# A change to a kernel

A Trainium2 kernel in raw Bass. Each change is traced through the code before it is run; then its result is given, and at the end why.

## The inputs

From the reference program:

~~~python
D_MODEL = 1024
BATCH = 1
SEQ = 256
DEPTH = 2
GRID_W = 64
ROPE_THETA = 10000.0
NORM_EPS = 1e-6
Q_BLOCK = 128
GDN_HEADS = 4
GDN_DK = 128
GDN_DV = 128
GDN_CONV = 5
GDN_CHUNK = 64
DIFF_HEADS = 4
DIFF_DQK = 64
DIFF_DV = 2 * DIFF_DQK
GQA_HEADS = 8
GQA_KV = 2
GQA_DH = 64
N_BRANCH = 3
GDN_W = GDN_HEADS * GDN_DV
DIFF_W = DIFF_HEADS * DIFF_DV
GQA_W = GQA_HEADS * GQA_DH
GDN_QKV = GDN_HEADS * (2 * GDN_DK + GDN_DV)
IN_SIZES = (
    GDN_QKV,
    GDN_W,
    2 * GDN_HEADS,
    2 * GDN_HEADS,
    DIFF_HEADS * 2 * DIFF_DQK,
    DIFF_HEADS * 2 * DIFF_DQK,
    DIFF_W,
    GQA_HEADS * GQA_DH,
    GQA_KV * GQA_DH,
    GQA_KV * GQA_DH,
    N_BRANCH * D_MODEL,
)
IN_COLS = sum(IN_SIZES)
N_GROUPS = 4
EXPERTS_PER_GROUP = 8
N_EXPERTS = N_GROUPS * EXPERTS_PER_GROUP
TOPK = 2
EXPERT_FF = 512
MOE_BLOCK = 256
kernel_name = 'hybrid_gdn_diff_axialgqa_hiermoe_encoder'
~~~

The reference program's inputs, by name, type and shape:

~~~text
x: float32 [1, 256, 1024]
attn_norm_w: float32 [2, 1024]
w_in: float32 [2, 1024, 7440]
gdn_conv_w: float32 [2, 5, 1536]
gdn_a_log: float32 [2, 2, 4]
gdn_dt_bias: float32 [2, 2, 4]
gdn_norm_w: float32 [2, 128]
diff_lambda: float32 [2, 4, 64]
diff_norm_w: float32 [2, 128]
gqa_q_norm_w: float32 [2, 64]
gqa_k_norm_w: float32 [2, 64]
w_branch_a: float32 [2, 512, 1024]
w_branch_b: float32 [2, 512, 1024]
w_branch_c: float32 [2, 512, 1024]
w_out: float32 [2, 1024, 1024]
ffn_norm_w: float32 [2, 1024]
router_group_w: float32 [2, 1024, 4]
router_group_b: float32 [2, 4]
router_expert_w: float32 [2, 1024, 32]
router_expert_b: float32 [2, 32]
expert_w_gate: float32 [2, 32, 1024, 512]
expert_w_up: float32 [2, 32, 1024, 512]
expert_w_down: float32 [2, 32, 512, 1024]
final_norm_w: float32 [1024]
~~~

## The kernel

This version passes the check below. Parts that the changes do not touch are left out, as marked.

~~~python
import concourse.bass as bass
from concourse import mybir
from contextlib import ExitStack
import math
F32 = mybir.dt.float32
F32R = mybir.dt.float32r
BF16 = mybir.dt.bfloat16
I32 = mybir.dt.int32
ALU = mybir.AluOpType
ACT = mybir.ActivationFunctionType
AX = mybir.AxisListType
P = 128
D_MODEL = 1024
SEQ = 256
NT = SEQ // P
KC = D_MODEL // P
EPS = 1e-6
HEADS = 4
DH = 128
TAPS = 5
N_EXPERTS = 32
# ... lines 22 to 27 left out
SETS = 3
JOBS = 48
LEVELS = 5
SCALE = 64 ** -0.5
C_Q, C_Z, C_BA, C_DQ, C_DK, C_DV, C_CQ, C_CKV, C_GATE = 0, 1536, 2048, 2064, 2576, 3088, 3600, 4112, 4368
RING = 6
UNITS = 5
U_CQ, U_CKV, U_DQ, U_DK, U_DV, U_GQ, U_GK, U_GV, U_Z = range(9)
ORDER = (2, 1, 0)
# ... lines 37 to 42 stand in the diff
K_SAME = K_LEVEL + 2 * (LEVELS - 1) * 64
K_UNIT = K_SAME + HEADS
K_COSD = K_UNIT + 32
K_SIND, K_COSG, K_SING = K_COSD + 128, K_COSD + 256, K_COSD + 384
K_IOTA = K_COSD + 512
K_LAM = K_IOTA + SEQ
K_THR = K_LAM + 4
K_HALF = K_THR + 8
K_INDEX = K_HALF + 16
K_ALL = K_INDEX + 1
def shape_constants():
# ... lines 54 to 62 left out
    part, row = np.arange(P) // 32, np.arange(P) % 32
    cols = np.arange(32)
    c[:, K_SAME:K_SAME + HEADS] = part[:, None] == np.arange(HEADS)
    c[:, K_UNIT:K_UNIT + 32] = row[:, None] == cols
    for d in range(2):
        for n in range(LEVELS):
# ... lines 69 to 74 left out
            else:
                pair = (row[:, None] // (2 * s) == first // (2 * s)) & second[:, None]
                m = (part[:, None] == np.arange(HEADS))[:, :, None] & pair[:, None, :]
                at = K_LEVEL + (d * (LEVELS - 1) + n - 1) * 64
# ... lines 79 to 82 left out
        cos, sin = np.cos(ang), np.sin(ang)
# ... lines 84 to 87 left out
    cc, sc = rope(pos % 64, 32)
    for at, t in ((K_COSD, cd), (K_SIND, sd), (K_COSG, np.concatenate([cr, cc], 1)), (K_SING, np.concatenate([sr, sc], 1))):
# ... lines 90 to 100 left out
def encoder_trunk(nc, x, attn_norm_w, w_in, gdn_conv_w, gdn_a_log, gdn_dt_bias, gdn_norm_w, diff_lambda, diff_norm_w,
# ... lines 102 to 104 left out
    depth = w_in.shape[0]
    top = ExitStack()
    start_of = {}
    def sb(name, cols, dt=F32):
        start_of[name] = (nc.sbuf_base + 31) // 32 * 32
        return top.enter_context(nc.sbuf_tensor(name, [P, cols], dt))
    def rounded(name, tensor, at, *dims):
        t = nc.alloc_sbuf_tensor_at(name, [P, math.prod(dims)], F32R, offset=start_of[tensor] + 4 * at)
        return view(t, 0, *dims)
    ring = sb("ring", RING * 4096)
    x_sb = sb("x_sb", NT * D_MODEL)
    hT = sb("hT", KC * SEQ)
# ... lines 117 to 119 left out
    cst = sb("cst", K_ALL)
    arena = sb("arena", 16160)
# ... lines 122 to 124 left out
    ps = [top.enter_context(nc.psum_tensor(f"ps{i}", [P, 512], F32)) for i in range(8)]
    def view(t, at, *dims):
        n = math.prod(dims)
        v = t[:, at:at + n]
        if len(dims) == 1:
            return v
        names = "abcd"[:len(dims)]
        return v.rearrange(f"p ({' '.join(names)}) -> p {' '.join(names)}", **dict(zip(names, dims)))
    ident = cst[:, K_IDENT:K_IDENT + P]
# ... lines 134 to 137 left out
        at = K_LEVEL + (direction * (LEVELS - 1) + n - 1) * 64
# ... lines 139 to 142 left out
    X = view(x_sb, 0, NT, D_MODEL)
    HT = view(hT, 0, KC, SEQ)
# ... lines 145 to 151 left out
    columns_in = param(TAPS * 12 + 2 * KC)
    convw, g_attn, g_router = columns_in[:, 0:60], columns_in[:, 60:68], columns_in[:, 68:76]
# ... lines 154 to 160 left out
    wba = param(KC, 16)
    convrows = param(128)
# ... lines 163 to 168 left out
    ss, rstd = tiny(NT), tiny(NT)
# ... lines 170 to 172 left out
    bar = tiny(NT, 16)
# ... lines 174 to 176 left out
    hss, hrs = tiny(16), tiny(16)
# ... lines 178 to 205 left out
    dv = view(arena, 2048, NT, 512)
    cqT = view(arena, 3072, HEADS, SEQ)
    ckT = view(arena, 4096, 2, SEQ)
    cv = view(arena, 4608, NT, 128)
    squares, gqa_tmp = view(arena, 6912, 2, 512), view(arena, 7936, 512)
# ... lines 211 to 220 left out
    QT, KT = view(arena, 8960, HEADS, SEQ), view(arena, 9984, HEADS, SEQ)
# ... lines 222 to 239 left out
    SPARE = (RING - 1) * 4096
    zs = view(ring, SPARE + 2048, NT, 512)
    sig = view(arena, 4096, 4, 512)
    HT_hi, HT_lo = rounded("hT_high", "ring", SPARE, KC, SEQ), rounded("hT_low", "hT", 0, KC, SEQ)
    w_hi = rounded("w_high", "arena", 8704, 4, 512)
    early_w_hi = rounded("early_w_high", "ring", SPARE + 2048, 4, 512)
    mergedT_hi, mergedT_lo = rounded("merged_high", "hT", 0, KC, SEQ), rounded("merged_low", "arena", 0, KC, SEQ)
# ... lines 247 to 252 stand in the diff
    merged = view(arena, 13088, NT, D_MODEL)
    ysq, ysq_a = view(arena, 11040, 1024), view(arena, 6656, 1024)
# ... lines 255 to 257 left out
    xg = view(arena, 576, KC, CAP)
    sg, hid, hidT = view(arena, 832, P), view(arena, 960, P), view(arena, 1088, 4, CAP)
# ... lines 260 to 266 stand in the diff
        return ring[:, (u % UNITS) * 4096:(u % UNITS + 1) * 4096]
    def expert_slot(n):
        return ring[:, n * 4096:(n + 1) * 4096] if n < RING else view(arena, 3872 + (n - RING) * 4096, 4096)
    def unit8(u):
        return slot(u).rearrange("p (c n) -> p c n", c=8)
    def bcast(ap, shape):
        return ap.broadcast_to(shape)
    names = {}
    def sem(name):
        if name not in names:
            names[name] = top.enter_context(nc.semaphore(name))
        return names[name]
    def sem_again(name, old):
        names[name] = sem(old)
        return names[name]
    landed = [sem(f"unit_landed{n}") for n in range(UNITS)]
    used_at = {}
    (m_sel, m_gathered, m_rows, m_turned, m_xg, m_tw, m_selwT, m_gu, m_sg, m_hid, m_hid_turned, m_hidT, m_down, m_y,
     m_end, m_scattered, m_chain, m_jobs, m_jobs_turned) = (
        sem("m_" + n) for n in ("selected", "gathered", "rows_copied", "rows_turned", "xg", "selw_turned", "selwT", "gate_up", "silu",
# ... lines 287 to 295 left out
    p_columns, p_early, p_late = sem("column_params_landed"), sem("early_params_landed"), sem("late_params_landed")
    def units_of(n):
        return len(range(n, N_FIXED, UNITS))
    def unit_landed(eng, l, u):
        eng.wait_ge(landed[u % UNITS], 16 * (l * units_of(u % UNITS) + u // UNITS + 1))
    def load_unit(sp, l, u):
        if u >= UNITS:
            sp.wait_ge(*used_at[u - UNITS])
        cols = {U_DQ: C_DQ, U_DK: C_DK, U_DV: C_DV, U_CQ: C_CQ, U_GQ: C_Q, U_GK: C_Q + 512, U_GV: C_Q + 1024, U_Z: C_Z}
# ... lines 305 to 307 left out
        if u in U_BRANCH:
            w = (w_branch_a, w_branch_b, w_branch_c)[ORDER[U_BRANCH.index(u)]]
            src = w[l:l + 1].rearrange("o (c p) n -> p (o c) n", p=P)
            dst = slot(u).rearrange("p (c n) -> p c n", c=4)
        elif u == U_CKV:
            src = w_in[l:l + 1, :, C_CKV:C_CKV + 256].rearrange("o (c p) n -> p (o c) n", c=KC)
            dst = unit8(u)[:, :, 0:256]
        elif u >= U_OUT:
            n = u - U_OUT
            src = w_out[l:l + 1, :, n * 512:(n + 1) * 512].rearrange("o (c p) n -> p (o c) n", c=KC)
            dst = unit8(u)
# ... lines 319 to 324 stand in the diff
    def load_early(sp, l):
        one = slice(l, l + 1)
        for dst, src in (
            (convrows[0:60], gdn_conv_w[one].rearrange("o k (c p) -> (o k c) p", p=P)),
            (convrows[60:68], attn_norm_w[one].rearrange("o (c p) -> (o c) p", p=P)),
            (convrows[68:76], ffn_norm_w[one].rearrange("o (c p) -> (o c) p", p=P)),
        ):
            sp.dma_start(dst, src).then_inc(p_columns, 16)
    def load_more(sp, l):
        one = slice(l, l + 1)
        for dst, src in (
            (qn_w, gqa_q_norm_w[one].broadcast_to([P, 64])),
            (kn_w, gqa_k_norm_w[one].broadcast_to([P, 64])),
            (wba, w_in[one, :, C_BA:C_BA + 16].rearrange("o (c p) n -> p (o c) n", c=KC)),
        ):
            sp.dma_start(dst, src).then_inc(p_early, 16)
    def load_decay(sp, l):
        one = slice(l, l + 1)
        for dst, src in (
            (g_ffns[l % 2], ffn_norm_w[one].rearrange("o (p c) -> p (o c)", c=KC)),
            (dt_bias, gdn_dt_bias[one].rearrange("o d h -> o (d h)").broadcast_to([P, 8])),
            (a_log, gdn_a_log[one].rearrange("o d h -> o (d h)").broadcast_to([P, 8])),
            (lamv_flat, diff_lambda[one].rearrange("o k d -> o (k d)").broadcast_to([P, 256])),
        ):
# ... lines 349 to 351 left out
        for dst, src in (
            (n_gdn, gdn_norm_w[one].rearrange("o p -> p o")),
            (n_diff, diff_norm_w[one].rearrange("o p -> p o")),
            (rw[:, :, 0:N_GROUPS], router_group_w[one].rearrange("o (c p) n -> p (o c) n", c=KC)),
            (rw[:, :, 8:ROUTER], router_expert_w[one].rearrange("o (c p) n -> p (o c) n", c=KC)),
            (rb[:, 0:N_GROUPS], router_group_b[one].broadcast_to([P, N_GROUPS])),
# ... lines 358 to 360 left out
    def load_expert(sp, l, e, n):
# ... lines 362 to 364 left out
        else:
            w = expert_w_down.rearrange("l e (p c) d -> (l e) p c d", c=4)
            dst = expert_slot(n).rearrange("p (o c d) -> p o c d", o=1, c=4)
        src = w[bass.ds(l * N_EXPERTS + e, 1)].rearrange("o p c f -> p o c f")
# ... lines 369 to 373 left out
    def load_tenth(sp, l, half):
        w = expert_w_gate.rearrange("l e (p c) f -> (l e) p c f", c=KC)
        src = w[bass.ds(l * N_EXPERTS + SETS, 1)].rearrange("o p c f -> p o c f")
        dst = tenth[:, :].rearrange("p (o c f) -> p o c f", o=1, c=KC)
        part = slice(4 * half, 4 * half + 4)
        sp.dma_start(dst[:, :, part], src[:, :, part]).then_inc(m_land[3 * SETS], 16)
    def chain(eng, s):
        count = [0]
        def link(ins):
            count[0] += 1
            ins.then_inc(s, 1)
            eng.wait_ge(s, count[0])
# ... lines 386 to 394 left out
    def roots(pool, asked, given, args):
        for n, a in enumerate(args):
            pool.wait_ge(asked, n + 1)
            half = cst[:, K_HALF:K_HALF + math.prod(a.shape[1:])]
            if len(a.shape) == 3:
                half = half.rearrange("p (t h) -> p t h", t=a.shape[1])
# ... lines 401 to 428 stand in the diff
    def x_ready(eng, l):
# ... lines 430 to 443 stand in the diff
                load_unit(sp, l, u)
            load_decay(sp, l)
        for u in range(UNITS, UNITS + 5):
            load_unit(sp, l, u)
# ... lines 448 to 470 stand in the diff
                pe.wait_ge(b_out, i - 1)
            for j in range(2 if items[i][0] == U_CKV else HEADS):
                ins = pe.transpose(ps[4 + i % 2][:, j * P:(j + 1) * P], rope_b[:, i % 2, j * P:(j + 1) * P], ident)
            ins.then_inc(b_turned, 1)
        for q, (u, c, cols) in enumerate(chunks_b):
            n = q // KC
# ... lines 477 to 483 stand in the diff
                bank, tok = ps[(2 * n + t) % 4][:, 0:cols], slice(t * P, (t + 1) * P)
                pe.matmul(bank, HT_hi[:, c, tok], w, start=(c == 0), stop=False)
                pe.matmul(bank, HT_hi[:, c, tok], w_low, start=False, stop=False)
# ... lines 487 to 498 stand in the diff
            if c == KC - 1 and n >= 2:
# ... lines 500 to 514 stand in the diff
            nh = 2 if u == U_CKV else HEADS
# ... lines 516 to 551 stand in the diff
            if c == 3:
                for t in range(NT):
# ... lines 554 to 557 left out
                        heads_out(2 * (n - 2) + t)
        for t in range(NT):
# ... lines 560 to 572 stand in the diff
            ra, rb_ = rope_a[:, i % 2], rope_b[:, i % 2]
            if u in (U_DQ, U_DK):
                cos = cst[:, K_COSD + t * 64:K_COSD + (t + 1) * 64]
                sin = cst[:, K_SIND + t * 64:K_SIND + (t + 1) * 64]
# ... lines 577 to 586 stand in the diff
                nh = 8 if u == U_CQ else 2
                w = qn_w if u == U_CQ else kn_w
                cos = cst[:, K_COSG + t * 64:K_COSG + (t + 1) * 64]
                sin = cst[:, K_SING + t * 64:K_SING + (t + 1) * 64]
# ... lines 591 to 600 stand in the diff
                tmp = gqa_tmp[:, 0:nh * 64]
                sin4 = sin.rearrange("p (g a d) -> p g a d", a=2, d=16)
                for a in range(2):
                    for g in range(2):
                        ins = v.tensor_tensor(tmp.rearrange("p (h g a d) -> p h g a d", g=2, a=2, d=16)[:, :, g, a],
                                        qw.rearrange("p (h g a d) -> p h g a d", g=2, a=2, d=16)[:, :, g, 1 - a],
                                        bcast(sin4[:, g, a].unsqueeze(1), [P, nh, 16]), ALU.mult)
                link(ins)
                link(v.tensor_tensor(qw.rearrange("p (h d) -> p h d", d=64), qw.rearrange("p (h d) -> p h d", d=64),
                                     bcast(cos.unsqueeze(1), [P, nh, 64]), ALU.mult))
                link(v.tensor_tensor(tmp, tmp, qw, ALU.add))
                got()
                if u == U_CQ:
                    v.tensor_tensor(rb_.rearrange("p (h d) -> p h d", d=64), tmp.rearrange("p (h d) -> p h d", d=64),
                                    bcast(hrs[:, 0:8].unsqueeze(2), [P, 8, 64]), ALU.mult).then_inc(b_rope, 1)
                else:
                    for a in range(2):
                        ins = v.tensor_tensor(rb_[:, 0:256].rearrange("p (h a d) -> p h a d", a=2, d=64)[:, :, a],
# ... lines 619 to 687 stand in the diff
            project_sync(sp, 0)
        @block.tensor
        def _(pe):
            project_tensor(pe, 0)
        @block.scalar
        def _(act):
# ... lines 694 to 699 stand in the diff
            project_pool(pool, 0)
    for l in range(depth):
        g_ffn = g_ffns[l % 2]
        c_score, c_max, c_exp, c_prob = sem("c_scores"), sem("c_max"), sem("c_exp"), sem("c_probs")
        c_turned, c_pT, c_pv, c_y, c_chain = (sem("c_" + n) for n in ("turned", "probsT", "pv", "y", "chain"))
        d_fill, d_empty, d_conv, d_silu, d_sq, d_norm = (sem("d_" + n) for n in ("fill", "empty", "conv", "silu", "squares", "norm"))
        d_asked, d_root = sem("d_root_asked"), sem("d_root")
        g_dve, g_act = sem("g_dve"), sem("g_act")
        STEPS = 8
        first_fill = [s if s < 4 else 4 + 2 * (s - 4) for s in range(STEPS + 1)]
        pieces = [[("proj", 0, 0), ("proj", 0, 1)], [("proj", 1, 0), ("proj", 1, 1)], [("proj", 2, 0), ("tok", 0, 0), ("tok", 0, 1)],
                  [("proj", 2, 1), ("tok", 1, 0), ("tok", 1, 1)], [], [], [("back", 0, 0), ("back", 0, 1)],
                  [("back", 1, 0), ("back", 1, 1), ("tok", 2, 0), ("tok", 2, 1)]]
        LATE = 6
# ... lines 714 to 720 stand in the diff
        f_asked, f_root = sem("f_root_asked"), sem("f_root")
        streamed = [u for u in range(U_Z, U_OUT)]
# ... lines 723 to 725 left out
        used_at.update({u: (f_used, q + 1) for u, q in ended.items()})
        def chunk(u, j, low=False):
            at = (j % 4) * 1024 + j // 4 * 512 if u in U_BRANCH else j * 512
            return (w_lo[u % UNITS] if low else slot(u))[:, at:at + 512]
# ... lines 730 to 733 left out
        e_gc, e_gcc, e_gr, e_kk, e_d, e_e, e_m = (sem("e_" + n) for n in ("gc", "gc_copied", "gc_rows", "kk", "diff", "exp", "masked"))
        tok = (qtok, ktok, vtok)
        used_at.update({U_GQ + g: (d_fill, filled("proj", g)) for g in range(3)})
        with nc.Block() as block:
# ... lines 738 to 837 left out
            def _(act):
# ... lines 839 to 846 left out
                def exps(s):
# ... lines 848 to 850 left out
                    for m in range(2):
                        for t in range(NT):
                            ins = act.activation(probs[:, s % 2, m, t], ps[2 * (s % 2) + m][:, t * SEQ:(t + 1) * SEQ], ACT.Exp,
                                                 bias=nmx[:, s % 2, 2 * m + t:2 * m + t + 1], scale=SCALE,
                                                 accum_out=rsum[:, s % 2, 2 * m + t:2 * m + t + 1])
                    ins.then_inc(c_exp, 1)
                def empty(kind, g, w):
                    f = fills_at[kind, g, w]
                    act.wait_ge(d_fill, f + 1)
                    bank = ps[6 + f % 2]
                    if kind == "proj":
                        if g == 2 and w == 0:
                            act.wait_ge(d_conv, 2)
                        dst, src = pad[:, g % 2, 2 * w:2 * w + 2, 2:2 + SEQ], bank[:, :].rearrange("p (h t) -> p h t", h=2)
                    elif kind == "tok":
                        dst, src = tok[g][:, w], bank[:, :].rearrange("p (h d) -> p h d", h=HEADS)
                    else:
                        if g == 0 and w == 0:
                            act.wait_ge(d_conv, 6)
                        dst, src = (QT, KT)[g][:, :, w * P:(w + 1) * P], bank[:, :].rearrange("p (h t) -> p h t", h=HEADS)
                    act.activation(dst, src, ACT.Copy).then_inc(d_empty, 1)
# ... lines 872 to 874 left out
                def square(g):
                    act.wait_ge(d_empty, filled("tok", g))
                    act.activation(conv_flat[:, g % 2], tok[g].rearrange("p t h d -> p (t h d)"),
                                   ACT.Square).then_inc(d_sq, 1)
                def emptied(pieces):
                    for piece in pieces:
                        empty(*piece)
                        if piece in (("tok", 0, 1), ("tok", 1, 1)):
# ... lines 883 to 888 stand in the diff
                    if s in (1, 2):
                        silu(s - 1)
                    for m in range(1 if s < 4 else 2):
# ... lines 892 to 895 left out
                        act.activation(probsT[:, f % 2].rearrange("p k q -> p (k q)"), ps[4][:, :], ACT.Copy).then_inc(c_pT, 1)
# ... lines 897 to 903 left out
            def _(v):
# ... lines 905 to 987 left out
                for s in range(STEPS):
# ... lines 989 to 998 left out
                    else:
                        v.wait_ge(c_prob, s + 1)
                        for m in range(2):
                            h = 2 * (s - 4) + m
                            ins = v.tensor_tensor(yc[:, :, h * 64:(h + 1) * 64],
                                                  ps[5][:, 0:256].rearrange("p (t m e) -> p t m e", t=NT, m=2)[:, :, m],
                                                  bcast(rinv[:, b, 2 * m:2 * m + 2].unsqueeze(2), [P, NT, 64]), ALU.mult)
# ... lines 1006 to 1008 left out
            @block.gpsimd
            def _(pool):
# ... lines 1011 to 1016 stand in the diff
        e_lt, e_y, e_ym, e_z, e_xa, e_chain = (sem("e_" + n) for n in ("lt", "y", "ym", "z", "updated", "chain"))
        e_u, e_v, e_kd, e_s, e_sc, e_ks, e_r, e_o, e_small, e_int = (
            sem("e_" + n) for n in ("u", "v", "kd", "s", "s_copied", "ks", "r", "o", "small", "qk_masked"))
        e_t, e_xt, e_lta, e_d_act, e_xb, e_xb_dve, e_di, e_di_act, e_di_pool = (
            sem("e_" + n) for n in ("inverse_turned", "dt", "jobs", "lt_packed_vector", "x_spread", "x_spread_vector", "blocks_vector", "blocks_act", "blocks_pool"))
        e_y6, e_ym6, e_ym6_act, e_t6, e_dt, e_dt_act, e_z6 = (
            sem("e_" + n) for n in ("y_last", "ym_last", "ym_last_act", "last_turned", "dt_vector", "dt_act", "z_last"))
        e_zero, e_lto = sem("e_zeroed"), sem("e_lt_off_blocks")
# ... lines 1025 to 1479 left out
                def high(y):
                    n = ORDER.index(y)
                    act.wait_ge(f_t, n + 1)
                    for j in range(2):
                        ins = act.activation(yT_hi[y][:, 2 * j:2 * j + 2].rearrange("p h t -> p (h t)"), yT_banks[y][j][:, :],
                                             ACT.Copy, scale=gains[y])
                    ins.then_inc(f_yh, 1)
# ... lines 1487 to 1525 left out
                def low(y):
                    n = ORDER.index(y)
                    v.wait_ge(f_yh, n + 1)
                    for j in range(2):
                        part = slice(2 * j, 2 * j + 2)
                        ins = v.scalar_tensor_tensor(yT_lo[y][:, part].rearrange("p h t -> p (h t)"), yT_banks[y][j][:, :], gains[y],
                                                     yT_hi[y][:, part].rearrange("p h t -> p (h t)"), ALU.mult, ALU.subtract)
                    ins.then_inc(f_yl, 1)
# ... lines 1534 to 1612 left out
        def jobs(eng, body, apart=0):
# ... lines 1614 to 1629 left out
        with nc.Block() as block:
# ... lines 1631 to 1692 left out
                def turn_x(n):
                    for t in range(NT):
                        pe.wait_ge(h_x, 2 * n + t + 1)
                        for c in range(4):
                            ins = pe.transpose(ps[2 * n + c // 2][:, (c % 2) * SEQ + t * P:(c % 2) * SEQ + (t + 1) * P],
                                               X[:, t, n * 512 + c * P:n * 512 + (c + 1) * P], ident)
                            if t == NT - 1 and c % 2:
                                ins.then_inc(h_xt, 1)
# ... lines 1701 to 1826 left out
            def _(act):
# ... lines 1828 to 1844 left out
                act.activation(junk[:, 0], X[:, 0], ACT.Square, accum_out=ss[:, 0:1]).then_inc(h_sq, 1)
                xT_out(1)
                act.wait_ge(h_r, 1)
                act.activation(routed, ps[4][:, 0:SEQ], ACT.Copy).then_inc(h_rt, 1)
                act.wait_ge(h_root, 1)
                act.wait_ge(h_x, 4)
                for t in range(NT):
                    act.activation(XN[:, t].rearrange("p (c f) -> p c f", c=KC), X[:, t].rearrange("p (f c) -> p c f", c=KC), ACT.Copy,
                                   scale=rstd[:, t:t + 1]).then_inc(h_xn, 1)
# ... lines 1854 to 1859 left out
                def job(J, i, k, r):
# ... lines 1861 to 1863 left out
                    act.activation(hidT.rearrange("p c s -> p (c s)"), bank_c[:, 0:P], ACT.Copy).then_inc(m_hidT, 1)
                    act.wait_ge(m_down, J)
# ... lines 1866 to 1878 stand in the diff
                link = chain(v, h_chain)
                def xT_out(n):
                    v.wait_ge(h_xt, 2 * n + 1)
                    v.tensor_copy(XT[:, 4 * n:4 * n + 2].rearrange("p c t -> p (c t)"), ps[2 * n][:, :]).then_inc(h_xt_dve, 1)
                def residual(n):
                    v.wait_ge(h_used, KC * (n + 1))
                    for t in range(NT):
                        dst = X[:, t, n * 512:(n + 1) * 512]
                        v.tensor_tensor(dst, dst, ps[4 + 2 * n + t][:, :], ALU.add).then_inc(h_x, 1)
                def merged_low(n):
                    v.tensor_tensor(mergedT_lo[:, 2 * n:2 * n + 2].rearrange("p c t -> p (c t)"), ps[n][:, :],
                                    mergedT_hi[:, 2 * n:2 * n + 2].rearrange("p c t -> p (c t)").bitcast(F32), ALU.subtract).then_inc(h_ml, 1)
                merged_low(1)
                for t in range(NT):
                    dst = merged[:, t, 512:D_MODEL]
                    link(v.tensor_tensor(sig[:, 2 + t], ps[2 + t][:, :], sig[:, 2 + t], ALU.mult))
                    v.tensor_tensor(dst, dst, sig[:, 2 + t], ALU.add).then_inc(f_m, 1)
# ... lines 1896 to 1991 left out
                def job(J, i, k, r):
# ... lines 1993 to 2004 left out
                    v.wait_ge(m_tw, J)
                    v.tensor_copy(selwT.rearrange("p t q -> p (t q)"), bank_c[:, 256:512]).then_inc(m_selwT, 1)
# ... lines 2007 to 2019 stand in the diff
                    v.wait_ge(z_root, 1)
                    v.wait_ge(z_w, 16)
                    for t in range(NT):
                        v.scalar_tensor_tensor(fin[:, t], X[:, t], rstd[:, t:t + 1], fw, ALU.mult, ALU.mult).then_inc(z_y, 1)
            @block.gpsimd
            def _(pool):
                pool.tensor_tensor(rw, rw, bcast(g_router.unsqueeze(2), [P, KC, 64]), ALU.mult).then_inc(h_gain, 1)
                pool.tensor_tensor(pair_sum, ident[:, 0:ROUTER], ident[:, 64:64 + ROUTER], ALU.add).then_inc(h_gain, 1)
                roots(pool, h_asked, h_root, [rstd])
# ... lines 2029 to 2040 left out
def kernel(**inputs):
# ... lines 2042 to 2047 left out
    for name in _INS:
        a = _np.ascontiguousarray(inputs[name])
        arrays[f"in_{name}_dram"] = a
        args.append(nc.dram_tensor(f"in_{name}_dram", a.shape, _mybir.dt.from_np(a.dtype), kind="ExternalInput").ap())
    c = shape_constants()
    arrays["consts_dram"] = c
    args.append(nc.dram_tensor("consts_dram", c.shape, _mybir.dt.from_np(c.dtype), kind="ExternalInput").ap())
    for i, (shape, dtype) in enumerate(_OUTS):
        dt = _mybir.dt.from_np(_np.dtype(dtype))
        args.append(nc.dram_tensor(f"out_{i}_dram", shape, dt, kind="ExternalOutput").ap())
# ... lines 2058 to 2061 left out
~~~

## The check

Each version is built for the chip and then run in the instruction-level simulator with its race detector on. The run must end, and the outputs must be finite and agree with the reference within bounds. A version can fail by a data race, a semaphore race, a deadlock, NaN or inf, wrong values, a read of memory that it has not written, or a refusal by the build. The simulator fills memory that was never written with NaN and refuses most reads of bytes that still belong to an earlier tile.

## Change 1, to the kernel above

~~~diff
--- before.py
+++ after.py
@@ -37,6 +37,7 @@
 U_GATE0, U_BRANCH, U_GATE1 = (9, 12, 15), (11, 14, 17), (10, 13, 16)
 U_OUT = 18
 N_FIXED = 20
+NARROW_W = 256 + 16
 K_IDENT, K_ONES, K_UF, K_UB, K_SF, K_SB = (128 * n for n in range(6))
 K_FIRST = 768
 K_LEVEL = K_FIRST + 2 * 32
@@ -247,6 +248,7 @@
     o_w_hi = rounded("o_w_high", "arena", 2048, 3, 512)
     b_HT_lo = rounded("b_hT_low", "arena", 11008, KC, SEQ)
     b_w_hi = rounded("b_w_high", "arena", 13056, 6, 512)
+    b_n_hi = rounded("b_narrow_high", "arena", 8448, KC, NARROW_W)
     w_lo = [rounded(f"w_low{n}", "ring", n * 4096, 4096) for n in range(UNITS)]
     yT_hi = [rounded(f"yT_high{n}", "arena", at, HEADS, SEQ) for n, at in enumerate((6656, 1024, 2048))]
     yT_lo = [rounded(f"yT_low{n}", "arena", at, HEADS, SEQ) for n, at in enumerate((15136, 11040, 3072))]
@@ -260,7 +262,7 @@
     ymoe = view(arena, 1216, 256)
     rows = view(arena, 1472, 256)
     junk = view(arena, 0, NT, D_MODEL)
-    spread_sb = view(arena, 2048, SEQ)
+    spread_sb = view(arena, 10624, SEQ)
     fin = view(xn, 0, NT, D_MODEL)
     fw = view(arena, 1792, D_MODEL)
     def slot(u):
@@ -319,6 +321,9 @@
         else:
             src = w_in[l:l + 1, :, cols[u]:cols[u] + 512].rearrange("o (c p) n -> p (o c) n", c=KC)
             dst = unit8(u)
+        if l == 0 and u == 0:
+            sp.dma_start(dst[:, 0:2], src[:, 0:2]).then_inc(s_first, 16)
+            dst, src = dst[:, 2:KC], src[:, 2:KC]
         sp.dma_start(dst, src).then_inc(landed[u % UNITS], 16)
     def last_unit(n):
         return max(u for u in range(N_FIXED) if u % UNITS == n)
@@ -401,28 +406,28 @@
             pool.tensor_tensor(a, a, half, ALU.pow).then_inc(given, 1)
     z_sq, z_asked, z_root, z_w, z_out, z_y = (sem("z_" + n) for n in ("squares", "root_asked", "root", "gain", "stored", "y"))
     s_x, s_ident, s_cst = (top.enter_context(nc.semaphore(n)) for n in ("x_landed", "identity_landed", "constants_landed"))
-    m_x = sem("m_x_written")
-    a_squares, a_asked, a_root, a_spread, a_turned, a_convt, a_gain, a_ht = (
-        sem("a_" + n) for n in ("squares", "root_asked", "root", "root_spread", "turned", "columns_turned", "gain", "hT"))
-    a_banks, spread = ps[4:8], ps[3][:, 0:SEQ]
-    b_hh, b_hl, b_hlp, b_hi, b_lo, b_used = (sem("b_" + n) for n in ("hT_high", "hT_low", "hT_low_pool", "w_high", "w_low", "w_used"))
+    m_x, m_x_dve = sem("m_x_written_act"), sem("m_x_written_vector")
+    s_half = top.enter_context(nc.semaphore("half_landed"))
+    s_first = top.enter_context(nc.semaphore("first_weights_landed"))
+    a_squares, a_asked, a_root, a_spread, a_spread_kept, a_turned, a_convt, a_gain, a_sum, a_ht = (
+        sem("a_" + n) for n in ("squares", "root_asked", "root", "root_spread", "root_spread_kept", "turned", "columns_turned", "gain", "hT_summed", "hT"))
+    a_banks, spread, columns_bank = ps[4:8], ps[7][:, 0:SEQ], ps[7][:, 0:76]
+    b_hh, b_hl, b_hi, b_lo, b_used, b_wba = (sem("b_" + n) for n in ("hT_high", "hT_low", "w_high", "w_low", "w_used", "beta_columns"))
     b_free, b_rope, b_turned, b_out = sem("b_free"), sem("b_rope"), sem("b_turned"), sem("b_out")
-    b_chain, b_sq, b_ba, b_asked, b_root = sem("b_chain"), sem("b_squares"), sem("b_ba"), sem("b_root_asked"), sem("b_root")
+    b_chain, b_sq, b_asked, b_root = sem("b_chain"), sem("b_squares"), sem("b_root_asked"), sem("b_root")
     streamed_b = (U_CQ, U_CKV, U_DQ, U_DK, U_DV)
     items = [(u, t) for u in streamed_b for t in range(NT)]
     roped = 8
-    chunks_b = [(u, j, 256 if u == U_CKV else 512) for u in streamed_b for j in range(KC)]
+    chunks_b = [(u, j, NARROW_W if u == U_CKV else 512) for u in streamed_b for j in range(KC)]
     NARROW = streamed_b.index(U_CKV) * KC
     def place_of(q):
-        if NARROW <= q < NARROW + KC:
-            return 2 + (q - NARROW) // 2, 256 * (q % 2)
-        return (q if q < NARROW else q - NARROW - KC) % 6, 0
+        return (q if q < NARROW else q - KC) % 6
+    def is_narrow(q):
+        return chunks_b[q][0] == U_CKV
     def high_b(q):
-        n, at = place_of(q)
-        return b_w_hi[:, n, at:at + chunks_b[q][2]]
+        return b_n_hi[:, q - NARROW] if is_narrow(q) else b_w_hi[:, place_of(q)]
     def held_by(q):
-        return max((p for p in range(q) if place_of(p)[0] == place_of(q)[0] and (chunks_b[p][2] == 512 or place_of(p) == place_of(q) or chunks_b[q][2] == 512)),
-                   default=None)
+        return max((p for p in range(q) if not is_narrow(p) and place_of(p) == place_of(q)), default=None) if not is_narrow(q) else None
     used_at.update({u: (b_used, KC * (n + 1)) for n, u in enumerate(streamed_b)})
     def product_done(i):
         return b_used, KC * (i // NT + 1)
@@ -430,14 +435,15 @@
         if l == 0:
             eng.wait_ge(s_x, 16)
         else:
-            eng.wait_ge(m_x, 4)
+            eng.wait_ge(m_x, 2)
+            eng.wait_ge(m_x_dve, 2)
     def project_sync(sp, l):
         if l == 0:
             sp.dma_start(cst[:, 0:P], consts[:, 0:P]).then_inc(s_ident, 16)
-            sp.dma_start(cst[:, K_HALF:K_ALL], consts[:, K_HALF:K_ALL]).then_inc(s_ident, 16)
+            load_early(sp, l)
             sp.dma_start(X, x.rearrange("b (t p) d -> p (b t) d", p=P)).then_inc(s_x, 16)
-            load_early(sp, l)
             load_unit(sp, l, 0)
+            sp.dma_start(cst[:, K_HALF:K_ALL], consts[:, K_HALF:K_ALL]).then_inc(s_half, 16)
             sp.dma_start(cst[:, P:K_HALF], consts[:, P:K_HALF]).then_inc(s_cst, 16)
             load_more(sp, l)
             for u in range(1, UNITS):
@@ -448,23 +454,20 @@
         sp.wait_ge(s_cst, 16)
         sp.wait_ge(p_late, 16 * (10 * l + 4))
     def project_tensor(pe, l):
-        pe.wait_ge(s_ident, 32)
-        x_ready(pe, l)
+        pe.wait_ge(s_ident, 16)
+        pe.wait_ge(p_columns, 16 * 3 * (l + 1))
+        pe.transpose(columns_bank, convrows[0:76], ident[0:76, 0:76]).then_inc(a_convt, 1)
+        if l == 0:
+            pe.wait_ge(s_x, 16)
         for c in range(KC):
+            if l:
+                pe.wait_ge((m_x, m_x_dve)[c // 2 % 2], c // 4 + 1)
+            if c == KC - 2:
+                pe.wait_ge(a_gain, 1)
             for t in range(NT):
                 ins = pe.transpose(a_banks[c // 2][:, (c % 2) * SEQ + t * P:(c % 2) * SEQ + (t + 1) * P],
                                    X[:, t, c * P:(c + 1) * P], ident)
-            if c % 2:
-                ins.then_inc(a_turned, 1)
-            if c == 3:
-                pe.wait_ge(p_columns, 16 * 3 * (l + 1))
-                pe.transpose(ps[2][:, 0:76], convrows[0:76], ident[0:76, 0:76]).then_inc(a_convt, 1)
-        pe.wait_ge(a_root, 1)
-        for t in range(NT):
-            ins = pe.matmul(spread[:, t * P:(t + 1) * P], bcast(rstd[:, t:t + 1], [P, P]), ident, start=True, stop=True)
-        ins.then_inc(a_spread, 1)
-        for n in range(2):
-            pe.matmul(ps[0][:, :], ident, X[:, 0, 0:512], start=True, stop=True)
+            ins.then_inc(a_turned, 1)
         def heads(i):
             pe.wait_ge(b_rope, i + 1)
             if i >= 2:
@@ -477,7 +480,7 @@
             if c == 0 and n >= 2:
                 pe.wait_ge(b_free, 2 * n - 2)
             if q < KC:
-                pe.wait_ge(*((b_hl, c // 2 + 1) if c < 4 else (b_hlp, c // 2 - 1)))
+                pe.wait_ge(b_hl, c + 1)
             pe.wait_ge(b_lo, q + 1)
             w, w_low = high_b(q), w_lo[u % UNITS][:, c * 512:c * 512 + cols]
             for t in range(NT):
@@ -487,12 +490,10 @@
                 ins = pe.matmul(bank, b_HT_lo[:, c, tok], w, start=False, stop=(c == KC - 1))
             ins.then_inc(b_used, 1)
             if q == KC - 1:
-                pe.wait_ge(p_early, 16 * 3 * (l + 1))
-                for t in range(NT):
-                    for cc in range(KC):
-                        ins = pe.matmul(ps[7][:, t * 16:(t + 1) * 16], HT[:, cc, t * P:(t + 1) * P], wba[:, cc],
-                                        start=(cc == 0), stop=(cc == KC - 1))
-                ins.then_inc(b_ba, 1)
+                pe.wait_ge(a_root, 1)
+                for t in range(NT):
+                    ins = pe.matmul(spread[:, t * P:(t + 1) * P], bcast(rstd[:, t:t + 1], [P, P]), ident, start=True, stop=True)
+                ins.then_inc(a_spread, 1)
             if q == NARROW + KC + 1:
                 for t in range(NT):
                     heads(t)
@@ -500,15 +501,36 @@
                 for t in range(NT):
                     heads(2 * (n - 1) + t)
         unit_landed(pe, l, U_GQ)
+        pe.wait_ge(a_ht, 4)
         for c in range(KC):
             pe.matmul(ps[6][:, 0:SEQ], unit8(U_GQ)[:, c, 0:DH], HT[:, c], start=(c == 0), stop=(c == KC - 1))
+    def weights_high(act, l, q):
+        u, c, cols = chunks_b[q]
+        if q == 0 and l == 0:
+            act.wait_ge(s_first, 16)
+        elif c == 0 or (q == 2 and l == 0):
+            unit_landed(act, l, u)
+        if q == NARROW:
+            act.wait_ge(b_wba, 1)
+        if held_by(q) is not None:
+            act.wait_ge(b_used, held_by(q) + 1)
+        act.activation(high_b(q), unit8(u)[:, c, 0:cols], ACT.Copy).then_inc(b_hi, 1)
+    def weights_low(v, q):
+        u, c, cols = chunks_b[q]
+        v.wait_ge(b_hi, q + 1)
+        v.tensor_tensor(w_lo[u % UNITS][:, c * 512:c * 512 + cols], unit8(u)[:, c, 0:cols], high_b(q).bitcast(F32),
+                        ALU.subtract).then_inc(b_lo, 1)
+    def columns_out(v):
+        v.wait_ge(a_convt, 1)
+        v.tensor_copy(columns_in, columns_bank).then_inc(a_gain, 1)
     def project_scalar(act, l):
         def squares_of(i):
             act.wait_ge(*product_done(i))
+            act.wait_ge(a_root, 1)
             if i >= 2:
                 act.wait_ge(b_rope, i - 1)
             n = 512 if items[i][0] == U_CQ else 128
-            act.activation(squares[:, i % 2, 0:n], ps[i % 4][:, 0:n], ACT.Square).then_inc(b_sq, 1)
+            act.activation(squares[:, i % 2, 0:n], ps[i % 4][:, 0:n], ACT.Square, scale=rstd[:, i % NT:i % NT + 1]).then_inc(b_sq, 1)
         def heads_out(i):
             u, t = items[i]
             dst = {U_DQ: dqT, U_DK: dkT, U_CQ: cqT, U_CKV: ckT}[u]
@@ -516,36 +538,24 @@
             act.wait_ge(b_turned, i + 1)
             act.activation(dst[:, :, t * P:(t + 1) * P],
                            ps[4 + i % 2][:, 0:nh * P].rearrange("p (j q) -> p j q", j=nh), ACT.Copy).then_inc(b_out, 1)
-        def high(j):
-            act.wait_ge(a_ht, j + 1)
-            act.activation(HT_hi[:, 2 * j:2 * j + 2], HT[:, 2 * j:2 * j + 2], ACT.Copy).then_inc(b_hh, 1)
-        def w_high(q):
-            u, c, cols = chunks_b[q]
-            if c == 0:
-                unit_landed(act, l, u)
-            if held_by(q) is not None:
-                act.wait_ge(b_used, held_by(q) + 1)
-            act.activation(high_b(q), unit8(u)[:, c, 0:cols], ACT.Copy).then_inc(b_hi, 1)
-        x_ready(act, l)
-        act.activation(junk[:, 0], X[:, 0], ACT.Square, accum_out=ss[:, 0:1]).then_inc(a_squares, 1)
-        if l:
-            w_high(0)
-            w_high(1)
-            high(0)
-            high(1)
-        else:
-            high(0)
-            w_high(0)
-            high(1)
-            w_high(1)
-        w_high(2)
-        high(2)
-        w_high(3)
-        high(3)
+        def high(c):
+            act.wait_ge(a_turned, c + 1)
+            act.activation(HT_hi[:, c], a_banks[c // 2][:, (c % 2) * SEQ:(c % 2 + 1) * SEQ], ACT.Copy,
+                           scale=g_attn[:, c:c + 1]).then_inc(b_hh, 1)
+        def squares_of_x(t):
+            act.activation(junk[:, t], X[:, t], ACT.Square, accum_out=ss[:, t:t + 1]).then_inc(a_squares, 1)
+        act.wait_ge(a_gain, 1)
         for q, (u, c, cols) in enumerate(chunks_b):
             n = q // KC
-            if q >= 4:
-                w_high(q)
+            if q < KC:
+                high(q)
+            if not (l and q < 2):
+                weights_high(act, l, q)
+            if q == 3:
+                x_ready(act, l)
+                squares_of_x(0)
+            if q == 5:
+                squares_of_x(1)
             if q == NARROW + KC:
                 for t in range(NT):
                     squares_of(t)
@@ -560,13 +570,14 @@
             heads_out(roped - 2 + t)
         for t in range(NT):
             act.wait_ge(*product_done(roped + t))
-            act.activation(dv[:, t], ps[(roped + t) % 4][:, :], ACT.Copy)
+            act.activation(dv[:, t], ps[(roped + t) % 4][:, :], ACT.Copy, scale=rstd[:, t:t + 1])
     def project_vector(v, l):
         link = chain(v, b_chain)
         ask, got = root_asker(v, b_asked, b_root)
         def rope(i):
             u, t = items[i]
             src = ps[i % 4]
+            root = rstd[:, t:t + 1]
             v.wait_ge(*product_done(i))
             if i >= 2:
                 v.wait_ge(b_turned, i - 1)
@@ -577,10 +588,10 @@
                 s4 = src[:, :].rearrange("p (h a d) -> p h a d", a=2, d=32)
                 r4 = rb_.rearrange("p (h a d) -> p h a d", a=2, d=32)
                 for a in range(2):
-                    v.tensor_tensor(r4[:, :, a], s4[:, :, 1 - a],
-                                    bcast(sin[:, a * 32:(a + 1) * 32].unsqueeze(1), [P, 8, 32]), ALU.mult)
-                v.tensor_tensor(ra.rearrange("p (h d) -> p h d", d=64), src[:, :].rearrange("p (h d) -> p h d", d=64),
-                                bcast(cos.unsqueeze(1), [P, 8, 64]), ALU.mult).then_inc(b_free, 1)
+                    v.scalar_tensor_tensor(r4[:, :, a], s4[:, :, 1 - a], root,
+                                           bcast(sin[:, a * 32:(a + 1) * 32].unsqueeze(1), [P, 8, 32]), ALU.mult, ALU.mult)
+                v.scalar_tensor_tensor(ra.rearrange("p (h d) -> p h d", d=64), src[:, :].rearrange("p (h d) -> p h d", d=64), root,
+                                       bcast(cos.unsqueeze(1), [P, 8, 64]), ALU.mult, ALU.mult).then_inc(b_free, 1)
                 v.wait_ge(b_free, i + 1)
                 v.tensor_tensor(rb_, rb_, ra, ALU.add).then_inc(b_rope, 1)
             else:
@@ -591,10 +602,11 @@
                 qw = gqn[:, i % 2, 0:nh * 64]
                 v.wait_ge(p_early, 16 * 3 * (l + 1))
                 v.wait_ge(b_sq, i + 1)
-                v.tensor_tensor(qw.rearrange("p (h d) -> p h d", d=64), src[:, 0:nh * 64].rearrange("p (h d) -> p h d", d=64),
-                                bcast(w.unsqueeze(1), [P, nh, 64]), ALU.mult)
+                v.scalar_tensor_tensor(qw.rearrange("p (h d) -> p h d", d=64), src[:, 0:nh * 64].rearrange("p (h d) -> p h d", d=64), root,
+                                       bcast(w.unsqueeze(1), [P, nh, 64]), ALU.mult, ALU.mult)
                 if u == U_CKV:
-                    v.tensor_copy(cv[:, t], src[:, 128:256])
+                    v.tensor_scalar(cv[:, t], src[:, 128:256], root, None, ALU.mult)
+                    v.tensor_scalar(bar[:, t], src[:, 256:NARROW_W], root, None, ALU.mult)
                 link(v.tensor_reduce(hss[:, 0:nh], squares[:, i % 2, 0:nh * 64].rearrange("p (h d) -> p h d", d=64), AX.X, ALU.add))
                 v.sem_inc(b_free, 1)
                 ask(v.tensor_scalar(hrs[:, 0:nh], hss[:, 0:nh], 1.0 / 64, EPS, ALU.mult, ALU.add))
@@ -619,69 +631,55 @@
                                               tmp.rearrange("p (h d) -> p h d", d=64),
                                               bcast(hrs[:, 0:2].unsqueeze(2), [P, 2, 64]), ALU.mult)
                     ins.then_inc(b_rope, 1)
-        def scaled(j):
-            v.wait_ge(a_turned, j + 1)
-            for c in (2 * j, 2 * j + 1):
-                ins = v.scalar_tensor_tensor(HT[:, c], a_banks[j][:, (c % 2) * SEQ:(c % 2 + 1) * SEQ], g_attn[:, c:c + 1], spread_sb,
-                                             ALU.mult, ALU.mult)
-            ins.then_inc(a_ht, 1)
-        def low(j):
-            v.wait_ge(b_hh, j + 1)
-            v.tensor_tensor(b_HT_lo[:, 2 * j:2 * j + 2], HT[:, 2 * j:2 * j + 2], HT_hi[:, 2 * j:2 * j + 2].bitcast(F32),
-                            ALU.subtract).then_inc(b_hl, 1)
-        def w_low(q):
-            u, c, cols = chunks_b[q]
-            v.wait_ge(b_hi, q + 1)
-            v.tensor_tensor(w_lo[u % UNITS][:, c * 512:c * 512 + cols], unit8(u)[:, c, 0:cols], high_b(q).bitcast(F32),
-                            ALU.subtract).then_inc(b_lo, 1)
-        x_ready(v, l)
-        v.tensor_tensor_reduce(junk[:, 1], X[:, 1], X[:, 1], 1.0, 0.0, ALU.mult, ALU.add, accum_out=ss[:, 1:2]).then_inc(a_squares, 1)
-        v.wait_ge(a_squares, NT)
-        v.tensor_scalar(rstd, ss, 1.0 / D_MODEL, EPS, ALU.mult, ALU.add).then_inc(a_asked, 1)
-        v.wait_ge(a_convt, 1)
-        v.tensor_copy(columns_in, ps[2][:, 0:76]).then_inc(a_gain, 1)
-        if l:
-            w_low(0)
-        v.wait_ge(a_spread, 1)
-        v.tensor_copy(spread_sb, spread).then_inc(a_gain, 1)
-        v.wait_ge(a_gain, 2)
-        scaled(0)
-        scaled(1)
-        if l == 0:
-            w_low(0)
-        low(0)
-        w_low(1)
-        low(1)
-        scaled(2)
-        w_low(2)
-        scaled(3)
-        w_low(3)
-        v.wait_ge(s_cst, 16)
+        def low(c):
+            v.wait_ge(b_hh, c + 1)
+            v.scalar_tensor_tensor(b_HT_lo[:, c], a_banks[c // 2][:, (c % 2) * SEQ:(c % 2 + 1) * SEQ], g_attn[:, c:c + 1],
+                                   HT_hi[:, c].bitcast(F32), ALU.mult, ALU.subtract).then_inc(b_hl, 1)
+        v.wait_ge(a_gain, 1)
         for q, (u, c, cols) in enumerate(chunks_b):
             n = q // KC
-            if q >= 4:
-                w_low(q)
+            if q < KC:
+                low(q)
+            if not (l and q == 0):
+                weights_low(v, q)
+            if q == KC - 2:
+                v.wait_ge(a_squares, NT)
+                v.tensor_scalar(rstd, ss, 1.0 / D_MODEL, EPS, ALU.mult, ALU.add).then_inc(a_asked, 1)
+            if q == KC + 2:
+                v.wait_ge(a_spread, 1)
+                v.tensor_copy(spread_sb, spread).then_inc(a_spread_kept, 1)
+                v.wait_ge(a_root, 1)
+                v.wait_ge(s_cst, 16)
             if q in (NARROW + KC - 1, NARROW + KC):
                 rope(q - NARROW - KC + 1)
             if n >= 2 and c in (3, 6):
                 rope(2 * (n - 1) + c // 6)
-        v.wait_ge(b_ba, 1)
-        v.tensor_copy(bar, ps[7][:, 0:32].rearrange("p (t n) -> p t n", t=NT))
     def project_pool(pool, l):
-        pool.wait_ge(s_ident, 32)
+        pool.wait_ge(s_half, 16)
         roots(pool, a_asked, a_root, [rstd])
-        for j in (2, 3):
-            pool.wait_ge(b_hh, j + 1)
-            pool.tensor_tensor(b_HT_lo[:, 2 * j:2 * j + 2], HT[:, 2 * j:2 * j + 2], HT_hi[:, 2 * j:2 * j + 2].bitcast(F32),
-                               ALU.subtract).then_inc(b_hlp, 1)
+        pool.wait_ge(p_early, 16 * 3 * (l + 1))
+        unit_landed(pool, l, U_CKV)
+        pool.tensor_copy(unit8(U_CKV)[:, :, 256:NARROW_W], wba).then_inc(b_wba, 1)
+        def normed(j):
+            part = slice(2 * j, 2 * j + 2)
+            if j == 0:
+                pool.wait_ge(b_hl, KC)
+                pool.wait_ge(a_spread_kept, 1)
+            pool.tensor_tensor(HT[:, part], HT_hi[:, part].bitcast(F32), b_HT_lo[:, part].bitcast(F32), ALU.add).then_inc(a_sum, 1)
+            pool.wait_ge(a_sum, j + 1)
+            pool.tensor_tensor(HT[:, part], HT[:, part], bcast(spread_sb.unsqueeze(1), [P, 2, SEQ]), ALU.mult).then_inc(a_ht, 1)
+        normed(0)
         if l == 0:
             pool.wait_ge(s_cst, 16)
             pool.tensor_copy(strict_bf, strict[0])
             pool.tensor_copy(ones_bf, ones)
+        roots(pool, b_asked, b_root, [hrs[:, 0:8], hrs[:, 0:8], hrs[:, 0:2], hrs[:, 0:2]])
+        for j in range(1, 4):
+            normed(j)
+        if l == 0:
             pool.memset(rw[:, :, N_GROUPS:8], 0.0)
             pool.memset(rw[:, :, ROUTER:], 0.0)
             pool.memset(rb[:, N_GROUPS:8], -3e38)
-        roots(pool, b_asked, b_root, [hrs[:, 0:8], hrs[:, 0:8], hrs[:, 0:2], hrs[:, 0:2]])
     with nc.Block() as block:
         @block.sync
         def _(sp):
@@ -694,6 +692,7 @@
             project_scalar(act, 0)
         @block.vector
         def _(v):
+            columns_out(v)
             project_vector(v, 0)
         @block.gpsimd
         def _(pool):
@@ -714,7 +713,7 @@
         fills_at = {k: n for n, k in enumerate(k for step in pieces for k in step)}
         def filled(kind, g):
             return fills_at[kind, g, 1] + 1
-        f_hl, f_hi, f_lo, f_used = (sem("f_" + n) for n in ("hT_low", "w_high", "w_low", "w_used"))
+        f_hh, f_hl, f_hi, f_lo, f_used = (sem("f_" + n) for n in ("hT_high", "hT_low", "w_high", "w_low", "w_used"))
         f_sq_b, f_sq, f_yn, f_on, f_zc, f_zs, f_ya, f_t, f_yh, f_yl, f_sig, f_m, f_chain = (
             sem("f_" + n) for n in ("squares_b", "squares", "y_normed", "o_normed", "z_copied", "z_silu", "ya", "turned", "yT_high", "yT_low", "gates",
                                     "merged", "chain"))
@@ -883,6 +882,8 @@
                             square(piece[1])
                 exps(0)
                 exps(1)
+                for j in range(2):
+                    act.activation(HT_hi[:, 4 * j:4 * j + 4], HT[:, 4 * j:4 * j + 4], ACT.Copy).then_inc(f_hh, 1)
                 for s in range(STEPS):
                     if s < LATE:
                         emptied(pieces[s])
@@ -1011,6 +1012,7 @@
                 cleared(pool, "h_", "f_", "m_", "expert_landed")
                 roots(pool, d_asked, d_root, [qrs, qrs])
                 pool.wait_ge(d_fill, filled("proj", 2))
+                pool.wait_ge(f_hh, 2)
                 for j in range(4):
                     pool.tensor_tensor(HT_lo[:, 2 * j:2 * j + 2], HT[:, 2 * j:2 * j + 2], HT_hi[:, 2 * j:2 * j + 2].bitcast(F32),
                                        ALU.subtract).then_inc(f_hl, 1)
@@ -1866,13 +1868,16 @@
                     act.activation(ymoe, bank_d[:, 0:256], ACT.Copy).then_inc(m_y, 1)
                 act.wait_ge(h_nb, 1)
                 jobs(act, job)
+                if l + 1 < depth:
+                    for q in range(2):
+                        weights_high(act, l + 1, q)
                 act.wait_ge(m_scattered, 1)
                 for q in (0, 2):
                     act.activation(X[:, :, q * 256:(q + 1) * 256], ps[q][:, :].rearrange("p (t n) -> p t n", t=NT), ACT.Copy).then_inc(m_x, 1)
                 if l + 1 < depth:
                     project_scalar(act, l + 1)
                 else:
-                    act.wait_ge(m_x, 4)
+                    x_ready(act, depth)
                     act.activation(fin[:, 0], X[:, 0], ACT.Square, accum_out=ss[:, 0:1]).then_inc(z_sq, 1)
             @block.vector
             def _(v):
@@ -2007,13 +2012,16 @@
                     v.wait_ge(m_y, v.snap(J + 1))
                 jobs(v, job)
                 v.drain().then_inc(m_end, 1)
+                if l + 1 < depth:
+                    weights_low(v, 0)
+                    columns_out(v)
                 v.wait_ge(m_scattered, 1)
                 for q in (1, 3):
-                    v.tensor_copy(X[:, :, q * 256:(q + 1) * 256], ps[q][:, :].rearrange("p (t n) -> p t n", t=NT)).then_inc(m_x, 1)
+                    v.tensor_copy(X[:, :, q * 256:(q + 1) * 256], ps[q][:, :].rearrange("p (t n) -> p t n", t=NT)).then_inc(m_x_dve, 1)
                 if l + 1 < depth:
                     project_vector(v, l + 1)
                 else:
-                    v.wait_ge(m_x, 4)
+                    x_ready(v, depth)
                     v.tensor_tensor_reduce(fin[:, 1], X[:, 1], X[:, 1], 1.0, 0.0, ALU.mult, ALU.add, accum_out=ss[:, 1:2]).then_inc(z_sq, 1)
                     v.wait_ge(z_sq, NT)
                     v.tensor_scalar(rstd, ss, 1.0 / D_MODEL, EPS, ALU.mult, ALU.add).then_inc(z_asked, 1)
~~~

### Trace

1. The hunks in order.
 - `NARROW_W = 272`. `b_n_hi` at arena 8448, size 8*272 = 2176, ends at 10624. `spread_sb` moves from 2048 to 10624.
 - The first unit's load is split, with new `s_first`. `m_x` is split into `m_x` and `m_x_dve`; `s_half`, `a_spread_kept`, `a_sum` and `b_wba` are new.
 - `spread` and `columns_bank` move to `ps[7]`. The CKV chunks become 272 columns wide in `b_n_hi`.
 - PE: column transpose first, then X transposes with one `a_turned` per c, then the spread at q == 7. The separate beta matmul goes.
 - Act: `high(c)` reads the transposed bank directly. The squares of X move to q == 3 and 5.
 - Vector: `low(c)` reads the same bank. `rope` takes the factor `root`. `scaled` goes.
 - Pool: `wba` is copied into the CKV unit, and HT is formed in `normed`.
 - Attention block: act writes `HT_hi` with `f_hh`, and pool waits on it.
 - End of the layer: `weights_high` for two chunks, `weights_low(0)` and `columns_out` move ahead of `m_scattered`.

2. Arena places. `gqa_tmp` is 7936..8448, `b_n_hi` 8448..10624, `spread_sb` 10624..10880, `b_HT_lo` 11008..13056, `b_w_hi` 13056..16128. These are disjoint, and 16128 is below 16160. QT (8960) and KT (9984..11008) are written only in the later block by `empty("back")`. Nothing printed collides here.

3. Does a 272-column product fit a bank? `bank = ps[...][:, 0:cols]` is 1088 bytes, below 2 KiB. The unit's row is 512 wide, so 256:272 exists. The pool's copy there follows `unit_landed(pool, l, U_CKV)` and `p_early`, and act waits `b_wba` 1 at q == NARROW. The low write to `w_lo` at c*512 lies in place over chunk c and follows `b_hi`. The wait on `b_wba` closes it.

4. Slots of `b_w_hi`. NARROW = 8. For q = 0..7 the place is q % 6; for q >= 16 it is (q-8) % 6. At q = 6 the place is 0, held by 0, so act waits `b_used` 1. At q = 16 the place is 2, held by q = 2, and the wait is 3. At q = 39 the place is 31 % 6 = 1, held by 33 (25 % 6 = 1), and the wait is 34. Each slot is released by its last user.

5. Can the early order deadlock? PE at q = 0 needs `b_hl` 1 and `b_lo` 1. Act does `high(0)` and `weights_high(0)`; vector does `low(0)` and `weights_low(0)`. PE at q = 7 waits `a_root`: act's squares at q = 3 and 5, then vector at q = 6 issues rstd, then pool's root. Act at q = 6 needs `b_used` 1, already given by PE. No cycle appears. `squares_of` and the dv copies read rstd after a wait on `a_root`, and vector waits `a_root` at q = 10, before the first rope at q = 15.

6. Reuse of `ps[7]`. Columns are written by PE, read by `columns_out`, and PE at c = 6 waits `a_gain` 1. The spread at q = 7 overwrites chunk 6; PE has by then waited `b_hl` 8, so both readers are done. Vector copies the spread at q = 10 after `a_spread`. Heads use `ps[4]` and `ps[5]` only. `ps[7]` is in order at these points.

7. Now the X transposes. The removed code gave `a_turned` only under `if c % 2:`, when a whole bank was written. The new code runs `ins.then_inc(a_turned, 1)` for every c, with `a_banks[c // 2]`. By hand: c = 0 writes `ps[4]` columns 0:256 and raises `a_turned` to 1. PE goes straight on to c = 1, writing `ps[4]` columns 256:512, all 128 partitions. Act in `high(0)` waits `a_turned` 1 and reads `ps[4]` columns 0:256. What orders the write of c = 1 after that read, or the read after that write? PE has no wait between c = 0 and c = 1 when l == 0, and act asks only for 1.

8. The bytes differ, but the bank and the quadrants are the same. The Trainium skill's PSUM page states that a PE write and a ScalarE read of one bank and quadrant at once raise `PSUM_COLLISION`, disjoint columns included, so the guard must be by bank. At l = 0 act has already passed `a_gain` and sits at `a_turned`, since X lands later, so the overlap is the expected schedule.

9. The same bank has a second unordered pair. Act's `high(1)` reads `ps[4]` after `a_turned` 2, while vector's `low(0)` reads `ps[4]` after `b_hh` 1. `high(1)` has no wait on `b_hl`. Act's `weights_high(0)` stands between, but it waits only on DMA. The same page counts ScalarE and VectorE reads of one bank as a collision too. For c = 2/3, 4/5 and 6/7 the pattern repeats in `ps[5]`, `ps[6]` and `ps[7]`.

10. Do the printed older lines keep banks apart? `rope` on CQ waits `b_sq`, `turn_x` increments when a bank is full, and `low(y)` waits for both banks of `high(y)`. The new lines leave that habit.

11. Attention block: pool begins with `cleared(pool, "h_", "f_", "m_", "expert_landed")`. Act in the same block increments the new `f_hh` (name `f_hT_high`) after `exps(1)`. Is the clear ordered before that increment? Pool's later waits follow its clear, but act waits on nothing printed that pool gives before `f_hh`; `d_root` is asked for only after act's later squares. The body of `cleared` and some act lines are left out. As printed, clear and increment are unordered, a second suspicion of the semaphore kind, though the clear comes at the block's start and the increment much later.

12. Moved reads at the end of a layer. `weights_high(l+1, 0..1)` writes arena 13056..14080, inside expert slot 8 (12064..16160). Act has passed `m_down` of its last job by then. Late expert loads are in lines left out, so nothing is decided there. `m_x` 2 and `m_x_dve` 2 match the two copies on each engine, and PE's wait per pair of chunks picks act for c = 0,1,4,5 and vector for 2,3,6,7, matching quarters 0,2 and 1,3.

13. `scalar_tensor_tensor` with one PSUM tensor, a [P,1] scalar from SBUF and one SBUF tensor is legal. Pool's new operands are all in SBUF.

14. Weighing. The unordered PE write and act read of one PSUM bank is met first, in the opening block and at the first chunk. The `f_hh` clear would come later. The forecast is a bank conflict, with the semaphore race next and a pass possible if the detector judges by bytes.

Verdict before the run: it fails with a data race (chance of passing: 30 in 100).

### Result

The version failed with a data race.

~~~text
PsumBankConflict: PSUM bank conflict (core 0): Activation READ(ps4) and the earlier PE WRITE(ps4) both use PSUM bank 4, partitions 0-31, and nothing orders them: the earlier instruction is PE instruction #5 and engine Activation is only synchronized with PE instructions through #3.
Prior Instruction I-115 :  PE Matmult out=[dt.float32@ps4_set+384:[[512, 128], [1, 128]]] in=[dt.float32@cst_set:[[2177, 128], [1, 128]], dt.float32@x_sb_set+1152:[[2048, 128], [1, 128]]] start_tensor_calc=True stop_tensor_calc=True is_transpose=True tile_size=(128, 128) tile_position=(0, 0)  update:S[a_turned]++1
Current Instruction I-479 : ACT Activation wait:S[a_turned]>=1 out=[dt.float32r@hT_high_50_set:[[2048, 128], [1, 256]]] in=[dt.float32@ps4_set:[[512, 128], [1, 256]], 0, dt.float32@par_set+76:[[1320, 128], [1, 1]], 0] func=ActivationFunctionType.Copy  update:S[b_hT_high]++1
~~~

## Trying a fix

Steps 7 and 8 found it: I-115, PE #5, writes ps4 from column 384; I-479's a_turned>=1 orders PE only through #3. Step 9's reader pair and step 11's f_hh clear, which likely also lacks an order, are mended too.

~~~diff
--- before.py
+++ after.py
@@ -540,5 +540,5 @@
                            ps[4 + i % 2][:, 0:nh * P].rearrange("p (j q) -> p j q", j=nh), ACT.Copy).then_inc(b_out, 1)
         def high(c):
-            act.wait_ge(a_turned, c + 1)
+            act.wait_ge(a_turned, c // 2 * 2 + 2)
             act.activation(HT_hi[:, c], a_banks[c // 2][:, (c % 2) * SEQ:(c % 2 + 1) * SEQ], ACT.Copy,
                            scale=g_attn[:, c:c + 1]).then_inc(b_hh, 1)
@@ -633,5 +633,5 @@
                     ins.then_inc(b_rope, 1)
         def low(c):
-            v.wait_ge(b_hh, c + 1)
+            v.wait_ge(b_hh, c // 2 * 2 + 2)
             v.scalar_tensor_tensor(b_HT_lo[:, c], a_banks[c // 2][:, (c % 2) * SEQ:(c % 2 + 1) * SEQ], g_attn[:, c:c + 1],
                                    HT_hi[:, c].bitcast(F32), ALU.mult, ALU.subtract).then_inc(b_hl, 1)
@@ -714,5 +714,6 @@
         def filled(kind, g):
             return fills_at[kind, g, 1] + 1
-        f_hh, f_hl, f_hi, f_lo, f_used = (sem("f_" + n) for n in ("hT_high", "hT_low", "w_high", "w_low", "w_used"))
+        f_hh = sem("d_hT_high")
+        f_hl, f_hi, f_lo, f_used = (sem("f_" + n) for n in ("hT_low", "w_high", "w_low", "w_used"))
         f_sq_b, f_sq, f_yn, f_on, f_zc, f_zs, f_ya, f_t, f_yh, f_yl, f_sig, f_m, f_chain = (
             sem("f_" + n) for n in ("squares_b", "squares", "y_normed", "o_normed", "z_copied", "z_silu", "ya", "turned", "yT_high", "yT_low", "gates",
~~~

Act now reads a bank after both its chunks are transposed, and vector after both act reads. No cycle arises: act's first wait on b_used, at q = 6, needs only low(0), hence b_hh 2. The d_ name leaves the set that pool clears in the attention block; d_ semaphores are likely cleared in a left-out block. Early reuse of expert slots and hidden clears at the layer's end remain the risk, so a pass is somewhat likelier than not. Chance of passing: 66 in 100.

The patched version passed the check.

The pass agrees with the bank-order cause; the patched version was not run on a chip. It cures the fault by waiting for whole banks, giving up act's and vector's start on a half-filled bank. The `f_hh` rename guessed at the left-out `cleared` lines and was not tested alone. The forecast's "needs only low(0)" is false: `pe.wait_ge(b_lo, q + 1)` also needs `weights_low(0)`.

## Why change 1 failed

The rule, from the Trainium skill's PSUM page: two engines in one bank and quadrant at once raise `PSUM_COLLISION`, disjoint columns included, and colliding readers mostly get wrong data. A chip could give wrong data here too (not run here).

The passing kernel had `if c % 2:` before the increment, and only vector's `scaled(j)` read the transposed X from a bank, once full.

The trace in hindsight. The verdict before the run was right. Steps 7 and 8 decided it, and they hold.

Step 8's "since X lands later" was a guess about DMA completion; the result does not need it. Step 9's second pair is unordered in the failing version's printed lines, but no run reported it; the patched version orders it through `b_hh`. Step 11's doubt over `f_hh` rested on left-out lines and stays open: the patched version moves the semaphore out of the `f_` names, and no run tested the bank waits without that. Step 12 left the expert loads undecided; the patched version passed with those lines as they were.

To carry over. When a semaphore changes from one increment per PSUM bank to one per part of a bank, check that no other engine may touch the same quadrants of that bank while the next part is written or another engine reads it. Guard by bank and quadrant, since separate columns are not enough.
